# A change to a kernel

A Trainium2 kernel in raw Bass. Each change is traced through the code before it is run; then its result is given, and at the end why.

## The inputs

From the reference program:

~~~python
D_MODEL = 1024
BATCH = 1
SEQ = 256
DEPTH = 2
CTX_LEN = 256
GRID_W = 64
N_MIXERS = 2
N_LAYERS_A = (DEPTH + 1) // 2
N_LAYERS_B = DEPTH // 2
BRANCH_WIDTH = D_MODEL
DA_HEAD_DIM = 64
DA_HEADS = BRANCH_WIDTH // (2 * DA_HEAD_DIM)
DA_QK_WIDTH = DA_HEADS * 2 * DA_HEAD_DIM
DA_IN_WIDTH = 2 * DA_QK_WIDTH + 2 * BRANCH_WIDTH
GQ_HEAD_DIM = 128
GQ_HEADS = BRANCH_WIDTH // GQ_HEAD_DIM
GQ_KV_HEADS = 2
GQ_Q_WIDTH = GQ_HEADS * GQ_HEAD_DIM
GQ_KV_WIDTH = GQ_KV_HEADS * GQ_HEAD_DIM
GQ_IN_WIDTH = GQ_Q_WIDTH + 2 * GQ_KV_WIDTH + BRANCH_WIDTH
ROPE_THETA = 10000.0
Q_BLOCK = 128
NORM_EPS = 1e-6
DEPTH_2 = 1
CHUNK = 64
HEAD_DIM = 64
MIX_WIDTH = D_MODEL
A_WIDTH = MIX_WIDTH // 2
B_WIDTH = MIX_WIDTH - A_WIDTH
A_HEADS = A_WIDTH // HEAD_DIM
B_HEADS = B_WIDTH // HEAD_DIM
KV_LATENT = 128
IDX_HEADS = 4
IDX_DIM = 32
TOPK_MAX = 256
NUM_BUCKETS = 32
MAX_DISTANCE = 128
ROPE_BASE = 10000.0
RMS_EPS = 1e-6
GN_EPS = 1e-5
IN_WIDTH = sum(IN_SIZES)
_drawn_inputs = setup_inputs
def setup_inputs(seed=0):
    out = dict(first_inputs(seed))
    for name, value in second_inputs(seed + 1).items():
        if name != "x":
            out[name + "_2"] = value
    return out
def setup_inputs(seed=0):
    import zlib
    import numpy as np
    out = dict(_drawn_inputs(seed))
    spreads = {}
    factors = {'b_qk_g': 3.729,
     'q_norm_w_2': 8.0,
     'k_norm_w_2': 8.0,
     'kv_norm_w_2': 8.0,
     'rel_bias_2': 14.674,
     'ret_gn_w_2': 103.063,
     'ret_gn_b_2': 93.225,
     'norm2_w_2': 13.773}
    for name, (base, spread) in spreads.items():
        noise = np.random.default_rng([zlib.crc32(name.encode()), seed]).standard_normal(out[name].shape)
        drawn = base * np.exp(spread * noise) if base else spread * noise
        out[name] = __import__('jax').numpy.asarray(drawn.astype(out[name].dtype))
    for name, factor in factors.items():
        out[name] = (out[name] * factor).astype(out[name].dtype)
    return out
~~~

## The kernel

This version passes the check below. Parts that the changes do not touch are left out, as marked.

~~~python
import math
from contextlib import ExitStack
import concourse.bass as bass
from concourse import mybir
F32 = mybir.dt.float32
F32R = mybir.dt.float32r
ALU = mybir.AluOpType
ACTF = mybir.ActivationFunctionType
AX_X = mybir.AxisListType.X
P = 128
D = 1024
KT = D // P
XT = 2
NT = 4
COLS = 512
HALF_KT = 4
RING = 3
RAW = 6
HEADS = 8
# ... lines 20 to 29 left out
C_SILU, C_PRE, C_ADAB, C_KV, C_SUB, N_COLS = 0, 16, 32, 80, 81, 82
FIRST, SECOND = range(HALF_KT), range(HALF_KT, KT)
class Sequence:
    def __init__(self, moved):
        self.moved, self.count, self.last = moved, {}, None
    def note(self, ins, sem):
        self.count[sem.name] = self.count.get(sem.name, 0) + 1
        self.last = (sem, self.count[sem.name])
    def freed(self, ins, name):
        self.last = self.moved(name)
# ... lines 40 to 73 left out
        return [0, 1, 2, 3]
    return [0, 1]
STEPS0 = [(n // HEADS + XT * light, n % HEADS) for n in range(XT * HEADS) for light in range(2)]
# ... lines 77 to 83 stand in the diff
def banks_plan():
    order = {b: [] for b in range(8)}
    place = {}
    def put(name, bank):
        place[name] = (bank, len(order[bank]))
        order[bank].append(name)
    turn = [0]
    def gemm_unit(stage, c, t):
        put((stage, c, t), turn[0] % 2)
        turn[0] += 1
# ... lines 94 to 100 left out
    def to_feature(stage, tiles):
        for t in tiles:
            for h in range(2):
                put((stage, t, h), 2 + (2 * t + h) % 4)
# ... lines 105 to 180 left out
        put(("turn_qa", t), 2 + t)
    for t in range(XT):
        put(("turn_ka", t), 6 + t)
# ... lines 184 to 191 stand in the diff
        put(("ret_y", t), 2 + t)
# ... lines 193 to 200 stand in the diff
        for h in range(2):
            put(("turn_o2", t, h), 2 + 4 * t + h)
    for c, t in BY_TILE:
        put(("out2", c, t), c)
# ... lines 205 to 215 left out
def block_kernel(nc, a, out):
    loads = loads_plan()
    load_no = {key: n for n, key in enumerate(loads)}
    halves = [key for key in loads if not key[0].startswith("ada")]
    half_no = {key: g for g, key in enumerate(halves)}
    place = banks_plan()
    ctx = ExitStack()
    with ctx:
        def sb(name, shape, dt=F32):
            return ctx.enter_context(nc.sbuf_tensor(name, shape, dt))
        def sem(name):
            return ctx.enter_context(nc.semaphore(name))
        xs = sb("xs", [P, NT, D])
        with ExitStack() as parts:
            act_hi = parts.enter_context(nc.sbuf_tensor("act_hi", [P, KT, NT * P], F32R))
            act_lo = parts.enter_context(nc.sbuf_tensor("act_lo", [P, KT, NT * P], F32R))
# ... lines 232 to 235 left out
        w_hi = sb("w_hi", [P, RING, 2048], F32R)
# ... lines 237 to 241 left out
        sc = sb("sc", [P, 8, COLS])
# ... lines 243 to 261 left out
        ss = sb("ss", [P, 256])
# ... lines 263 to 266 left out
        rsum = sb("rsum", [P, 2, 2])
        rinv = sb("rinv", [P, 2, 4])
# ... lines 269 to 275 left out
        kbT = q_flat[:, 2048:3072].rearrange("p (b n) -> p b n", b=4)
        kaT = q_flat[:, 3072:3328]
        iqT = q_flat[:, 3328:3584]
        ikT = q_flat[:, 3584:3840]
# ... lines 280 to 288 stand in the diff
        mix = z_flat[:, 0:2048].rearrange("p (t n) -> p t n", t=XT)
        gb = z_flat[:, 2048:3072].rearrange("p (t n) -> p t n", t=XT)
        vb = z_flat[:, 3072:4096].rearrange("p (t n) -> p t n", t=XT)
        qa_tok = gb
        score = gate0[:, 1, 0:COLS].rearrange("p (t k) -> p t k", t=XT)
# ... lines 294 to 302 left out
        psum = ctx.enter_context(nc.psum_tensor("psum", [P, 8, COLS], F32))
        toep_dram = nc.dram_tensor("toep_scratch", (HEADS, COLS), F32, kind="Internal").ap()
        landed = [sem(f"raw_landed{i}") for i in range(RAW)]
        ada0_landed = [sem(f"ada0_landed{i}") for i in range(8)]
        s_whi, s_wlo, s_wused = sem("w_hi_ready"), sem("w_lo_ready"), sem("w_first_half_used")
        s_adaused = sem("ada_first_half_used")
        full = [sem(f"bank{b}_full") for b in range(8)]
        free = [sem(f"bank{b}_free") for b in range(8)]
        s_v, s_a, s_g = sem("vector_seq"), sem("scalar_seq"), sem("pool_seq")
        s_cin, s_vec, s_sel = sem("c_in"), sem("vectors_in"), sem("selector_in")
        s_xin, s_ctxin, s_par, s_par1, s_par2 = sem("x_in"), sem("ctx_in"), sem("params_in"), sem("ada1_params_in"), sem("block2_in")
        s_cst = sem("cstat_ready")
        s_mod = sem("mod_rows_ready")
        s_silu = sem("silu_exp")
        s_silu_v = sem("silu_cols")
        s_xn, s_h, s_act = sem("xn_ready"), sem("act_hi_ready"), sem("act_ready")
        s_rot, s_attn = sem("rot_ready"), sem("attn_in_ready")
        s_mx, s_ex, s_comb, s_pt = sem("max_ready"), sem("exp_ready"), sem("probs_ready"), sem("probsT_ready")
        s_tanh, s_sq = sem("tanh_ready"), sem("square_sum_ready")
        s_powin, s_powout = sem("mean_ready"), sem("rstd_ready")
# ... lines 323 to 332 stand in the diff
        s_gain2, s_gain3 = sem("norm2_gain_in"), sem("norm3_gain_in")
        s_xn1, s_modc, s_vals = sem("xn1_ready"), sem("context_modulated"), sem("values1_copied")
        s_late, s_ka = sem("late_params_in"), sem("keys_normed")
        s_hsq = sem("head_square_sum_ready")
        s_res, s_yret = sem("residual_ready"), sem("retention_head_done")
# ... lines 338 to 379 left out
        def as_blocks(g, buf, at):
            key = halves[g]
            return buf[:, at, 0:half_size(key)].rearrange("p (k n) -> p k n", n=half_width(key))
        def lo_block(g, kk):
            return as_blocks(g, w_lo, load_no[halves[g]] % RAW)[:, kk, :]
        def hi_block(g, kk):
            if halves[g] not in ASIDE:
# ... lines 387 to 392 stand in the diff
            if key not in ASIDE:
                return [(w_hi[:, slots[g], 0:size], raw[:, at, 0:size], w_lo[:, at, 0:size])]
            parts = []
            for i, buf in enumerate((act_hi, act_lo)):
                r = slice(i * 1024, (i + 1) * 1024)
                parts.append((buf[:, HALF_KT:KT, XT * P:], raw[:, at, r].rearrange("p (k n) -> p k n", k=HALF_KT),
                              w_lo[:, at, r].rearrange("p (k n) -> p k n", k=HALF_KT)))
            return parts
# ... lines 401 to 415 left out
                key = (stage, c, 1) if stage == "gu" else (stage, c, gemm_tiles(stage, c)[-1])
                b, n = place[key]
                released[g] = (full[b], n + 1)
        slots, slot_free, last_in, in_ring = [], [], {}, 0
# ... lines 420 to 460 left out
        def _(sp):
# ... lines 462 to 490 left out
            for n in range(RAW, len(loads)):
                if loads[n] == ("out0", 1, 0):
                    b, at = place[("s0", NT * HEADS - 1, 1)]
# ... lines 494 to 497 left out
                if loads[n] == ("out1", 0, 0):
                    sp.wait_ge(s_res, NT)
                    load(gain2, a["norm1_w_2"][0].partition_broadcast(P), s_gain2)
                if loads[n] == ("gu", 0, 0):
                    b, at = place[("ret_s", HEADS - 1)]
                    sp.wait_ge(full[b], at + 1)
                    load(gain3, a["norm2_w_2"][0].partition_broadcast(P), s_gain3)
                if loads[n] == ("in2", 0, 0):
# ... lines 506 to 520 stand in the diff
                stream(n)
            for t in range(XT):
                sp.wait_ge(s_outr, 2 * (t + 1))
                sp.dma_start(out[0, t * P:(t + 1) * P, :], xs[:, t, :]).then_inc(s_store, 16)
            sp.wait_ge(s_store, 16 * XT)
        def bank_full(name):
            return full[place[name][0]]
        def bank_free(name):
            return free[place[name][0]]
        def finished(name):
            b, n = place[name]
            return full[b], n + 1
# ... lines 533 to 535 left out
        def tile_cols(t, n=1):
            return slice(t * P, (t + n) * P)
        def features1(stage, k):
            return sc[:, 4 + k % 4, 0:XT * P] if stage == "norm1" else v_flat[:, 2048 + XT * P * (k % 4):2048 + XT * P * (k % 4 + 1)]
        def query_rstd(p):
            t, h = divmod(p, HEADS)
            n0 = pow_at[("qk1", h // 4, t)][1] + h % 4
# ... lines 543 to 578 left out
        def _(pe):
# ... lines 580 to 611 left out
                    if k == HALF_KT - 1 and t == (gemm_tiles(stage, c)[-1] if stage != "gu" else XT - 1):
# ... lines 613 to 677 left out
            def to_feature(stage, tiles, src, parts=(0, 1)):
                for t in tiles:
                    pe.wait_ge(s_tok, tok_base[stage] + feature_no(stage, t) + 1)
                    for h in parts:
                        o = begin((stage, t, h))
                        for i in range(HALF_KT):
                            k = h * HALF_KT + i
                            mm = pe.transpose(o[:, tile_cols(i)], src[:, t, k * P:(k + 1) * P], ident[:])
                        mm.then_inc(bank_full((stage, t, h)), 1)
# ... lines 687 to 860 left out
            gemm_unit("in2", 1, 1, FIRST)
            for t in range(XT):
                pe.wait_ge(*moved(("in2", 0, t)))
                o = begin(("turn_c", t))
                for i, src in enumerate((lat, iq, ik4)):
                    mm = pe.transpose(o[:, tile_cols(i)], src[:, t, :], ident[:])
                mm.then_inc(bank_full(("turn_c", t)), 1)
# ... lines 868 to 883 stand in the diff
                for i in range(4):
                    mm = pe.transpose(o[:, tile_cols(i)], qa_tok[:, t, tile_cols(i)], ident[:])
                mm.then_inc(bank_full(("turn_qa", t)), 1)
# ... lines 887 to 918 left out
            def scores2(p):
                t, hp = divmod(p, 4)
                pe.wait_ge(s_mark, t + 1)
                o = [begin(("s2", p, e)) for e in range(2)]
                for e in range(2):
                    rows = slice(64 * e, 64 * e + 64)
                    pe.matmul(o[e][:, 0:256], qaT[rows, hp, tile_cols(t)], kaT[rows, :], start=True, stop=False)
                for e in range(2):
                    pe.matmul(o[e][:, 0:256], ident_r[:], taken[:, t, :], start=False, stop=True).then_inc(bank_full(("s2", p, e)), 1)
            def turn2(p):
                pe.wait_ge(s_ex, p + 1)
                turn_probs(("t2", p), sc[:, p % 2, :], 4)
            def values2(p):
                pe.wait_ge(*moved(("t2", p)))
                o = begin(("pv2", p))
                probs = sc[:, 2 + p % 2, :]
                for e in range(2):
                    for i in range(2):
# ... lines 937 to 986 stand in the diff
            gemm_unit("out2", 0, 1)
            gemm_unit("out2", 1, 1, FIRST)
            norm_tile("norm3", 0)
            gemm_unit("out2", 1, 1, SECOND)
            gemm_unit("gu", 0, 0)
            gemm_unit("gu", 1, 0, FIRST)
# ... lines 993 to 1002 left out
            def down(j):
                g = half_no[("down", j, 0)]
                pe.wait_ge(s_wlo, g + 1)
                for t in range(XT):
                    pe.wait_ge(*moved(("turn_h", j, t)))
                    for i in range(2):
                        k = 2 * (j % 2) + i
                        x_hi, x_lo = act_hi[:, k, tile_cols(XT + t)], act_lo[:, k, tile_cols(XT + t)]
                        for c in range(2):
# ... lines 1012 to 1021 stand in the diff
                    mm.then_inc(s_wused, 1)
            gemm_unit("gu", 0, 1)
            gemm_unit("gu", 1, 1, FIRST)
            turn_hidden(0)
            gemm_unit("gu", 1, 1, SECOND)
            down(0)
# ... lines 1028 to 1035 left out
        def _(act):
            seq = Sequence(moved)
            done_halves = [0]
            def split_through(g):
                while done_halves[0] <= min(g, len(halves) - 1):
                    n = done_halves[0]
                    at, size = load_no[halves[n]], half_size(halves[n])
# ... lines 1043 to 1045 left out
                    for hi, weights, _ in split_parts(n):
                        ins = act.activation(hi, weights, ACTF.Copy)
# ... lines 1048 to 1066 left out
            def norm_modulated(stage, l, k0=0, k1=KT):
                for k in range(k0, k1 + 2):
                    if k in (0, HALF_KT) and k < k1:
                        act.wait_ge(s_mod, 2 * l + 1 + k // HALF_KT)
                    if k < k1:
# ... lines 1072 to 1075 left out
                        seq.note(act.activation(sc[:, 4 + k % 4, r], psum[:, place[(stage, k)][0], r], ACTF.Identity,
                                                scale=mod[:, l, 0, k, 0:1], bias=mod[:, l, 1, k, 0:1]).then_inc(s_modx, 1), s_modx)
# ... lines 1078 to 1082 left out
            def to_feature(stage, tiles, parts=(0, 1)):
                for t in tiles:
                    act.wait_ge(*finished(features_used(stage, t)))
                    for h in parts:
                        act.wait_ge(*finished((stage, t, h)))
                        ps = psum[:, place[(stage, t, h)][0], :].rearrange("p (k n) -> p k n", k=HALF_KT)
                        dst = act_hi[:, h * HALF_KT:(h + 1) * HALF_KT, tile_cols(t)]
                        if stage == "turn_o0":
                            ins = act.activation(dst, ps, ACTF.Identity, scale=cols[:, C_SUB:C_SUB + 1], bias=zero[:])
                        else:
                            ins = act.activation(dst, ps, ACTF.Copy)
                        seq.note(ins.then_inc(s_h, 1), s_h)
            def move(dst, name, n=COLS, scale=1.0, wait_for=None):
# ... lines 1096 to 1102 stand in the diff
            def tanh_half(dst, name, n=COLS):
                act.wait_ge(*finished(name))
                seq.note(act.activation(dst, psum[:, place[name][0], 0:n], ACTF.Tanh, scale=0.5).then_inc(s_tanh, 1), s_tanh)
            def load(dst, src, s):
                act.dma_start(dst, src).then_inc(s, 16)
# ... lines 1108 to 1112 left out
            seq.note(act.activation(silu_t[:, 1, :], silu_t[:, 0, :], ACTF.Tanh, scale=0.5).then_inc(s_silu, 1), s_silu)
# ... lines 1114 to 1323 left out
            def split():
                split_through(done_halves[0])
            split()
            split()
            to_feature("turn_o1", [1])
            out_unit("out1", 0, 0)
            out_unit("out1", 1, 0)
            norm_square("norm2", 0, NT)
            split()
            out_unit("out1", 0, 1)
            split()
# ... lines 1335 to 1342 stand in the diff
                act.wait_ge(*finished(name))
                seq.note(act.activation(iq[:, t, :], ps[:, 128:256], ACTF.Copy).then_inc(s_a, 1), s_a)
                seq.note(act.activation(ik4[:, t, :].rearrange("p (r d) -> p r d", r=4),
                                         ps[:, 256:288].unsqueeze(1).broadcast_to((P, 4, 32)), ACTF.Copy).then_inc(s_a, 1), s_a)
                seq.note(act.activation(iw[:, t, :], ps[:, 288:292], ACTF.Copy, scale=0.5).then_inc(s_a, 1), s_a)
                square_sum(("lat", t), ps[:, 0:P], vecs[:], ss[:, ss_lat + t:ss_lat + t + 1])
# ... lines 1349 to 1353 left out
            def latent_parts(t):
# ... lines 1355 to 1357 left out
                seq.note(act.activation(cT[:, tile_cols(t)], tp[:, 0:P], ACTF.Copy,
                                         scale=cols[:, C_KV:C_KV + 1]).then_inc(s_a, 1), s_a)
                seq.note(act.activation(iqT[:, tile_cols(t)], tp[:, P:2 * P], ACTF.Copy).then_inc(s_a, 1), s_a)
                seq.freed(act.activation(ikT[:, tile_cols(t)], tp[:, 2 * P:3 * P], ACTF.Copy).then_inc(bank_free(nm), 1), nm)
            def index_relus(t):
                for i in range(4):
                    nm = ("idx", t, i)
                    act.wait_ge(*finished(nm))
                    seq.freed(act.activation(relus[:, t, i, :], psum[:, place[nm][0], 0:256], ACTF.Relu,
                                             scale=32.0 ** -0.5).then_inc(bank_free(nm), 1), nm)
            def key_squares(t):
                nm = ("latent", t)
                act.wait_ge(*finished(nm))
                square_sum(("ka", t), psum[:, place[nm][0], 0:64], vecs[:, 0:64], ss[:, ss_ka + t:ss_ka + t + 1])
# ... lines 1372 to 1388 stand in the diff
            split()
            for t in range(XT):
                move(qbT[:, :, tile_cols(t)], ("turn_qb", t))
# ... lines 1392 to 1401 stand in the diff
                    v = sc[:, p % 2, 256 * e:256 * e + 256]
                    done = s_ex if e else s_a
                    seq.note(act.activation(v, v, ACTF.Exp, bias=nmax[:, p % 2, e:e + 1],
                                             accum_out=rsum[:, p % 2, e:e + 1]).then_inc(done, 1), done)
            def probs2(p):
                move(sc[:, 2 + p % 2, :], ("t2", p), wait_for=("pv2", p - 2) if p >= 2 else None)
# ... lines 1408 to 1429 stand in the diff
            to_feature("turn_o2", [1])
            def norm3_square(t):
                act.wait_ge(*moved(("out2", 0, t)))
                act.wait_ge(*moved(("out2", 1, t)))
                square_sum(("norm3", t), xs[:, t, :],
                           sc[:, 2 * (t % 2):2 * (t % 2) + 2, :].rearrange("p a n -> p (a n)"),
                           ss[:, ss_norm[("norm3", t)]:ss_norm[("norm3", t)] + 1])
# ... lines 1437 to 1448 left out
            def hidden_hi(j):
                for t in range(XT):
# ... lines 1451 to 1453 left out
                    ps = psum[:, 6 + t, 0:256].rearrange("p (k n) -> p k n", k=2)
# ... lines 1455 to 1503 left out
        def _(dve):
            seq = Sequence(moved)
            done_halves = [0]
            def split_through(g):
                while done_halves[0] <= min(g, len(halves) - 1):
                    n = done_halves[0]
                    dve.wait_ge(s_whi, n + 1)
                    for hi, weights, rest in split_parts(n):
                        ins = dve.tensor_tensor(rest, weights, hi.bitcast(F32), ALU.subtract)
                    seq.note(ins.then_inc(s_wlo, 1), s_wlo)
                    done_halves[0] += 1
            def run_chunk(stage, c, unit, before_norm=False, ahead=4):
                g0 = half_no[(stage, c, 0)]
                tiles = gemm_tiles(stage, c)
                for t in tiles:
                    if t == tiles[-1] and not before_norm:
                        split_through(g0 + 3)
# ... lines 1521 to 1526 stand in the diff
            def mean_power(key, sums, width, scale, eps=EPS):
                i, n, w = pow_at[key]
                assert i == seq.count.get(s_powin.name, 0) and w == width, key
                seq.note(dve.tensor_scalar(ms[:, n:n + w], sums, scale, eps, ALU.mult, ALU.add).then_inc(s_powin, 1), s_powin)
# ... lines 1531 to 1536 left out
            def norm_in(stage, tiles):
                for t in tiles:
                    squares((stage, t))
                    n0 = ss_norm[(stage, t)]
# ... lines 1541 to 1555 left out
            def to_feature(stage, tiles, parts=(0, 1)):
                for t in tiles:
                    dve.wait_ge(*finished(features_used(stage, t)))
                    for h in parts:
                        name = (stage, t, h)
                        dve.wait_ge(s_h, h_base[stage] + 2 * feature_no(stage, t) + h + 1)
                        ps = psum[:, place[name][0], :].rearrange("p (k n) -> p k n", k=HALF_KT)
                        r = slice(h * HALF_KT, (h + 1) * HALF_KT)
                        lo, hi = act_lo[:, r, tile_cols(t)], act_hi[:, r, tile_cols(t)].bitcast(F32)
                        if stage == "turn_o0":
                            ins = dve.scalar_tensor_tensor(out=lo, in0=ps, scalar=cols[:, C_SUB:C_SUB + 1], in1=hi,
                                                           op0=ALU.mult, op1=ALU.subtract)
                        else:
                            ins = dve.tensor_tensor(lo, ps, hi, ALU.subtract)
                        seq.freed(ins.then_inc(bank_free(name), 1), name)
# ... lines 1571 to 1914 left out
            def split():
                split_through(done_halves[0])
# ... lines 1917 to 1926 left out
            split()
            to_feature("norm2", [0])
            post_scale(1, 1)
# ... lines 1930 to 1941 stand in the diff
                mean_power(("lat", t), ss[:, ss_lat + t:ss_lat + t + 1], 1, 1.0 / P)
                seq.freed(dve.tensor_scalar(lat[:, t, :], psum[:, place[name][0], 0:P], rs(("lat", t)), None,
                                            ALU.mult).then_inc(bank_free(name), 1), name)
            def query_means(t):
                squares(("qa", t))
                n0 = 120 + 8 * t
                seq.note(dve.tensor_reduce(ss[:, n0:n0 + 8], sc[:, 5 + t, :].rearrange("p (h d) -> p h d", d=64),
                                            AX_X, ALU.add).then_inc(s_v, 1), s_v)
                dve.wait_ge(*seq.last)
                mean_power(("qa", t), ss[:, n0:n0 + 8], 8, 1.0 / 64)
            def rope2(c, t):
                name, nm = ("in2", c, t), ("turn_qb" if c == 2 else "turn_kb", t)
                dve.wait_ge(*finished(name))
                rot_free(nm)
                rope(psum[:, place[name][0], :], (rope_c[:, 0, t, :], rope_c[:, 1, t, :]), 8, 32, rot_buf(nm), name)
# ... lines 1957 to 1969 left out
            def index_scores(t):
# ... lines 1971 to 1985 left out
            def top(t, first, last):
                acc = score[:, t, :]
                for _ in range(first, last):
                    dve.wait_ge(*seq.last)
                    seq.note(dve.max(best, acc).then_inc(s_v, 1), s_v)
                    dve.wait_ge(*seq.last)
                    seq.note(dve.match_replace(acc, best, acc, LOWEST).then_inc(s_v, 1), s_v)
# ... lines 1993 to 1996 left out
            def decayed(h):
                nm = ("ret_s", h)
                dve.wait_ge(*finished(nm))
# ... lines 2000 to 2024 stand in the diff
                    nm = ("s2", p, e)
                    dve.wait_ge(*finished(nm))
                    seq.freed(dve.scalar_tensor_tensor(out=buf[:, 256 * e:256 * e + 256], in0=psum[:, place[nm][0], 0:256],
                                                       scalar=r[:, 2 * hp + e:2 * hp + e + 1], in1=biasm[:, t, 2 * hp + e, ::-1],
                                                       op0=ALU.mult, op1=ALU.add).then_inc(bank_free(nm), 1), nm)
                dve.wait_ge(*seq.last)
                seq.note(dve.tensor_reduce(nmax[:, p % 2, :], buf.rearrange("p (e k) -> p e k", e=2), AX_X, ALU.max,
# ... lines 2032 to 2039 stand in the diff
                dst = mix[:, t, hp * P:(hp + 1) * P].rearrange("p (e d) -> p e d", e=2)
                seq.freed(dve.tensor_tensor(dst, ps, rinv[:, p % 2, 0:2].unsqueeze(2).broadcast_to((P, 2, 64)), ALU.mult)
                          .then_inc(bank_free(("pv2", p)), 1), ("pv2", p))
            def group_mean(t):
                squares(("gn", t))
                n0 = 140 + 16 * t + 8
                seq.note(dve.tensor_reduce(ss[:, n0:n0 + 8], sc[:, 6 + t, :].rearrange("p (h d) -> p h d", d=64), AX_X, ALU.add).then_inc(s_v, 1), s_v)
                dve.wait_ge(*seq.last)
                mean_power(("gn", t), ss[:, n0:n0 + 8], 8, 1.0 / 64, GN_EPS)
            def group_norm(t, first, last):
                yc = sc[:, 4 + t, :].rearrange("p (h d) -> p h d", d=64)
                flat = sc[:, 4 + t, :]
                for i in range(first, last):
                    dve.wait_ge(*seq.last)
                    if i == 0:
                        seq.note(dve.tensor_tensor(yc, yc, rs(("gn", t)).unsqueeze(2).broadcast_to((P, 8, 64)), ALU.mult).then_inc(s_v, 1), s_v)
                    elif i == 1:
                        seq.note(dve.tensor_tensor(flat, flat, gn_wb[:, 0, :], ALU.mult).then_inc(s_v, 1), s_v)
                    elif i == 2:
                        seq.note(dve.tensor_tensor(flat, flat, gn_wb[:, 1, :], ALU.add).then_inc(s_v, 1), s_v)
                    else:
                        seq.note(dve.scalar_tensor_tensor(out=mix[:, t, 512:1024], in0=flat, scalar=0.5, in1=gb[:, t, :],
                                                          op0=ALU.mult, op1=ALU.mult).then_inc(s_tok, 1), s_tok)
            latent(0)
            to_feature("norm2", [1])
            query_means(0)
            latent(1)
            split()
# ... lines 2068 to 2134 stand in the diff
            def add_out(c, t):
                nm = ("out2", c, t)
                dve.wait_ge(*finished(nm))
                v = xs[:, t, c * COLS:(c + 1) * COLS]
                seq.freed(dve.tensor_tensor(v, v, psum[:, place[nm][0], :], ALU.add).then_inc(bank_free(nm), 1), nm)
# ... lines 2140 to 2196 left out
def _constants():
# ... lines 2198 to 2212 left out
    inv = (f(10000.0) ** (-np.arange(half, dtype=f) / f(half))).astype(f)
    for name, ang in (("k_rope_a", axial(64)), ("k_rope_b", axial(128)), ("k_rope_c", tok.astype(f)[:, None] * inv)):
        t = np.stack([np.cos(ang), np.sin(ang)]).astype(f)
        k[name] = np.ascontiguousarray(t.reshape(2, XT, P, -1).transpose(2, 0, 1, 3))
# ... lines 2217 to 2223 stand in the diff
    bucket = np.where(rel > 0, 16, 0) + np.where(n < 8, n, np.minimum(large, 15))
    onehot = np.zeros((32, COLS), f)
    onehot[bucket, np.arange(COLS)] = 1.0
# ... lines 2227 to 2231 left out
def kernel(**inputs):
# ... lines 2233 to 2241 left out
    for key, v in arrays.items():
        args[key[3:]] = nc.dram_tensor(key, v.shape, mybir.dt.from_np(v.dtype), kind="ExternalInput").ap()
# ... lines 2244 to 2247 left out
~~~

## The check

Each version is built for the chip and then run in the instruction-level simulator with its race detector on. The run must end, and the outputs must be finite and agree with the reference within bounds. A version can fail by a data race, a semaphore race, a deadlock, NaN or inf, wrong values, a read of memory that it has not written, or a refusal by the build. The simulator fills memory that was never written with NaN and refuses most reads of bytes that still belong to an earlier tile.

## Change 1, to the kernel above

~~~diff
--- before.py
+++ after.py
@@ -77,7 +77,7 @@
 TILES0 = [0, 2, 1, 3]
 FEATURE_TILES = {"turn_o0": TILES0, "turn_o1": [0, 1], "turn_o2": [0, 1], "norm2": [0, 1], "norm3": [0, 1]}
 BY_TILE = [(0, 0), (1, 0), (0, 1), (1, 1)]
-ASIDE = {("out1", 1, 1), ("in2", 1, 1), ("out2", 1, 1), ("gu", 1, 1)}
+ASIDE = {("out1", 1, 1), ("in2", 1, 1), ("in2", 3, 1), ("out2", 0, 0), ("gu", 0, 0), ("down", 0, 0)}
 BESIDE_ATTENTION0 = {p: (6 + p // 16, (p // 4) % NT, [range(0, 1), range(1, 4), range(4, 5), range(5, 8)][p % 4])
                      for p in range(NT * HEADS)}
 SPLITS_BESIDE0 = [0, 5, 15, 17, 30]
@@ -184,8 +184,8 @@
         put(("turn_qb", t), 2 + t)
         put(("turn_kb", t), 4 + t)
     for p in range(4):
-        put(("s2", p, 0), 2)
-        put(("s2", p, 1), 3)
+        put(("s2", p, 0), 2 + 2 * (p % 2))
+        put(("s2", p, 1), 3 + 2 * (p % 2))
         put(("t2", p), 6)
         put(("pv2", p), 7)
     for t in range(XT):
@@ -193,8 +193,8 @@
     for h in range(HEADS):
         put(("ret_s", h), 4 + h % 2)
     for p in range(4, 8):
-        put(("s2", p, 0), 6)
-        put(("s2", p, 1), 7)
+        put(("s2", p, 0), 2 if p % 2 else 6)
+        put(("s2", p, 1), 3 if p % 2 else 7)
         put(("t2", p), 4)
         put(("pv2", p), 5)
     for t in range(XT):
@@ -280,9 +280,8 @@
         cT = q_flat[:, 3840:4096]
         biasm = kT[:].rearrange("p h n -> p (h n)").rearrange("p (h t k) -> p t h k", h=HEADS, t=XT)
         v_flat = vbuf[:].rearrange("p t n -> p (t n)")
-        y2 = v_flat[:, 0:2048].rearrange("p (t n) -> p t n", t=XT)
-        decay = v_flat[:, 0:2048].rearrange("p (h i) -> p h i", h=HEADS)
-        gn_wb = v_flat[:, 2048:3072].rearrange("p (w n) -> p w n", w=2)
+        decay = v_flat[:, 0:3072].rearrange("p (h i) -> p h i", h=HEADS)
+        gn_wb = v_flat[:, 3072:4096].rearrange("p (w n) -> p w n", w=2)
         onehot = v_flat[0:32, 3072:3584]
         toep = v_flat[0:HEADS, 3584:4096]
         z_flat = zbuf[:].rearrange("p t n -> p (t n)")
@@ -323,10 +322,9 @@
         s_tok = sem("gated_ready")
         s_rinv = sem("rinv_ready")
         s_lamin, s_lamout = sem("lambda_sums"), sem("lambda_exps")
-        s_toep, s_toepw, s_toepr, s_idx = sem("toep_ready"), sem("toep_written"), sem("toep_read"), sem("idx_relu_ready")
+        s_toepw, s_toepr = sem("toep_written"), sem("toep_read")
         s_store = sem("stored")
         s_outr = sem("out_ready")
-        s_yc = sem("centred")
         s_half = sem("minus_half")
         s_modx, s_psq = sem("x_modulated"), sem("product_square_sum_ready")
         s_mark, s_onehot = sem("taken_ready"), sem("onehot_in")
@@ -387,6 +385,11 @@
                 return as_blocks(g, w_hi, slots[g])[:, kk, :]
             row = HALF_KT + 2 * (kk % 2)
             return (act_hi, act_lo)[kk // 2][:, row:row + 2, XT * P:]
+        def hi_columns(g, i, c):
+            if halves[g] not in ASIDE:
+                return as_blocks(g, w_hi, slots[g])[:, i, c * COLS:(c + 1) * COLS]
+            row = HALF_KT + 2 * c
+            return (act_hi, act_lo)[i][:, row:row + 2, XT * P:]
         def split_parts(g):
             key = halves[g]
             at, size = load_no[key] % RAW, half_size(key)
@@ -506,15 +509,15 @@
                     b, at = place[("pv1", XT * HEADS - 1)]
                     sp.wait_ge(full[b], at + 1)
                     load(onehot, a["k_onehot"], s_onehot)
-                if loads[n] == ("in2", 2, 0):
+                if loads[n] == ("in2", 3, 0):
+                    b, at = place[("bias",)]
+                    sp.wait_ge(free[b], at + 1)
+                    sp.dma_start(toep_dram, toep).then_inc(s_toepw, 16)
                     sp.wait_ge(s_xn, xn_base["norm2"] + XT)
                     load(decay, a["k_decay"], s_par2)
+                    sp.wait_ge(s_toepw, 16)
                     load(gn_wb[:, 0, :], a["ret_gn_w_2"][0].partition_broadcast(P), s_par2)
                     load(gn_wb[:, 1, :], a["ret_gn_b_2"][0].partition_broadcast(P), s_par2)
-                if loads[n] == ("in2", 3, 0):
-                    sp.wait_ge(s_toep, 1)
-                    sp.dma_start(toep_dram, toep).then_inc(s_toepw, 16)
-                    sp.wait_ge(s_toepw, 16)
                     for t in range(XT):
                         band = bass.AP(toep_dram.tensor, t * P, [[1, P], [COLS, HEADS], [1, 256]])
                         load(biasm[:, t], band, s_toepr)
@@ -868,16 +871,19 @@
             gemm_unit("in2", 1, 1, SECOND)
             for t in range(XT):
                 pe.wait_ge(*moved(("turn_c", t)))
-            for t in range(XT):
+            def index_dots(t):
                 for i in range(4):
                     rows = slice(32 * i, 32 * i + 32)
                     o = begin(("idx", t, i))
                     pe.matmul(o[:, 0:256], iqT[rows, tile_cols(t)], ikT[rows, :], start=True, stop=True).then_inc(bank_full(("idx", t, i)), 1)
+            index_dots(0)
             for t in range(XT):
                 o = begin(("latent", t))
                 pe.matmul(o[:, 0:P], cT[:, tile_cols(t)], w_ukv[:].rearrange("p a d -> p (a d)"),
                               start=True, stop=True).then_inc(bank_full(("latent", t)), 1)
-            gemm_unit("in2", 2, 0)
+            gemm_unit("in2", 2, 0, FIRST)
+            index_dots(1)
+            gemm_unit("in2", 2, 0, SECOND)
             for t in range(XT):
                 pe.wait_ge(*moved(("in2", 1, t)))
                 o = begin(("turn_qa", t))
@@ -937,50 +943,56 @@
                         mm = pe.matmul(o[:, 64 * e:64 * e + 64], probs[:, tile_cols(2 * e + i)], va[:, i, :],
                                        start=(i == 0), stop=(i == 1))
                 mm.then_inc(bank_full(("pv2", p)), 1)
-            gemm_unit("in2", 4, 1, range(0, 2))
+            gemm_unit("in2", 4, 1, FIRST)
             for t in range(XT):
                 pe.wait_ge(*moved(("turn_qa", t)))
                 pe.wait_ge(*moved(("turn_ka", t)))
             scores2(0)
-            gemm_unit("in2", 4, 1, range(2, 6))
-            turn2(0)
+            gemm_unit("in2", 4, 1, range(4, 6))
             scores2(1)
             gemm_unit("in2", 4, 1, range(6, 8))
+            turn2(0)
+            scores2(2)
             values2(0)
-            for p in (1, 2):
-                turn2(p)
-                scores2(p + 1)
-                gemm_unit("in2", 5, 0, range(2 * p - 2, 2 * p))
-                values2(p)
+            turn2(1)
+            scores2(3)
+            gemm_unit("in2", 5, 0, range(0, 2))
+            values2(1)
+            turn2(2)
+            gemm_unit("in2", 5, 0, range(2, 3))
+            values2(2)
             turn2(3)
             for t in range(XT):
                 pe.wait_ge(*moved(("turn_qb", t)))
                 pe.wait_ge(*moved(("turn_kb", t)))
             ret_scores(0)
             ret_scores(1)
-            gemm_unit("in2", 5, 0, range(4, 6))
+            gemm_unit("in2", 5, 0, range(3, 4))
             values2(3)
             for t in range(XT):
                 pe.wait_ge(*moved(("in2", 4, t)))
             y_out = [begin(("ret_y", t)) for t in range(XT)]
             for h in range(HEADS):
-                if h < 2:
-                    gemm_unit("in2", 5, 0, range(6 + h, 7 + h))
-                elif h < 6:
-                    gemm_unit("in2", 5, 1, range(h - 2, h - 1))
+                if h < 4:
+                    gemm_unit("in2", 5, 0, range(4 + h, 5 + h))
+                elif h < 7:
+                    gemm_unit("in2", 5, 1, range(h - 4, h - 3))
                 ret_values(h)
                 if h + 2 < HEADS:
                     ret_scores(h + 2)
-                if h == 6:
-                    scores2(4)
+            scores2(4)
+            gemm_unit("in2", 5, 1, range(3, 4))
+            scores2(5)
+            gemm_unit("in2", 5, 1, range(4, 5))
             for p in range(4, 8):
                 turn2(p)
+                if p < 6:
+                    scores2(p + 2)
                 if p < 7:
-                    scores2(p + 1)
-                gemm_unit("in2", 5, 1, range(p, p + 1))
+                    gemm_unit("in2", 5, 1, range(p + 1, p + 2))
+                else:
+                    to_feature("turn_o2", [0], mix)
                 values2(p)
-                if p == 6:
-                    to_feature("turn_o2", [0], mix)
             gemm_unit("out2", 0, 0)
             to_feature("turn_o2", [1], mix)
             gemm_unit("out2", 1, 0)
@@ -1012,10 +1024,11 @@
                             w = slice(c * COLS, (c + 1) * COLS)
                             o = down_out[(t, c)]
                             last = j == FFN_STEPS - 1 and i == 1
-                            hi, lo = hi_block(g, i)[:, w], lo_block(g, i)[:, w]
-                            pe.matmul(o, x_hi, hi, start=(j == 0 and i == 0), stop=False)
+                            hi, lo = hi_columns(g, i, c), lo_block(g, i)[:, w]
+                            oh = o.rearrange("p (a n) -> p a n", a=2) if len(hi.shape) == 3 else o
+                            pe.matmul(oh, x_hi, hi, start=(j == 0 and i == 0), stop=False)
                             pe.matmul(o, x_hi, lo, start=False, stop=False)
-                            mm = pe.matmul(o, x_lo, hi, start=False, stop=last)
+                            mm = pe.matmul(oh, x_lo, hi, start=False, stop=last)
                             if last:
                                 mm.then_inc(bank_full(("down", t, c)), 1)
                 if not last:
@@ -1096,7 +1109,7 @@
                 act.wait_ge(*finished(name))
                 if wait_for:
                     act.wait_ge(*finished(wait_for))
-                src = psum[:, place[name][0], 0:n]
+                src = psum[0:dst.shape[0], place[name][0], 0:n]
                 if len(dst.shape) == 3:
                     src = src.rearrange("p (k n) -> p k n", k=dst.shape[1])
                 seq.freed(act.activation(dst, src, ACTF.Copy, scale=scale).then_inc(bank_free(name), 1), name)
@@ -1335,8 +1348,9 @@
             to_feature("norm2", [0])
             split()
             out_unit("out1", 1, 1)
+            split()
+            move(toep, ("bias",))
             norm_square("norm2", 1, NT + 1)
-            split()
             def small_parts(t):
                 name = ("in2", 0, t)
                 ps = psum[:, place[name][0], :]
@@ -1372,17 +1386,18 @@
             small_parts(0)
             to_feature("norm2", [1])
             queries(0)
+            split()
             small_parts(1)
             split()
             latent_parts(0)
             latent_parts(1)
             split()
+            index_relus(0)
             queries(1)
-            index_relus(0)
-            index_relus(1)
             key_squares(0)
             key_squares(1)
             split()
+            index_relus(1)
             for t in range(XT):
                 move(qaT[:, :, tile_cols(t)], ("turn_qa", t), scale=0.125)
             split()
@@ -1392,10 +1407,9 @@
             for t in range(XT):
                 move(kaT[:, tile_cols(t)], ("turn_ka", t), n=P)
             split()
-            split()
-            move(kbT[:, :, tile_cols(0)], ("turn_kb", 0), scale=0.125)
-            move(vb[:, 0, :], ("in2", 4, 0))
-            move(kbT[:, :, tile_cols(1)], ("turn_kb", 1), scale=0.125)
+            for t in range(XT):
+                move(kbT[:, :, tile_cols(t)], ("turn_kb", t), scale=0.125)
+            split()
             def exp2(p):
                 act.wait_ge(s_mx, (NT + XT) * HEADS + p + 1)
                 for e in range(2):
@@ -1408,22 +1422,19 @@
             for p in range(4):
                 exp2(p)
                 probs2(p)
-                if p == 1:
-                    move(vb[:, 1, :], ("in2", 4, 1))
-                    split()
-                elif p == 3:
+                if p % 2:
                     split()
             tanh_half(gb[:, 0, :], ("in2", 5, 0))
-            split()
             for p in range(4, 8):
                 exp2(p)
-                if p == 7:
-                    to_feature("turn_o2", [0])
+                if p == 4:
+                    for t in range(XT):
+                        move(sc[:, 4 + t, :], ("ret_y", t))
                 probs2(p)
                 if p == 4:
                     for t in range(XT):
-                        act.wait_ge(s_yc, t + 1)
                         square_sum(("gn", t), sc[:, 4 + t, :], sc[:, 6 + t, :])
+            to_feature("turn_o2", [0])
             tanh_half(gb[:, 1, :], ("in2", 5, 1))
             split()
             split()
@@ -1521,6 +1532,16 @@
                     unit(c, t)
                 if not before_norm:
                     split_through(g0 + ahead)
+            def split_piece(i):
+                n = done_halves[0]
+                hi, weights, rest = split_parts(n)[i]
+                dve.wait_ge(s_whi, n + 1)
+                ins = dve.tensor_tensor(rest, weights, hi.bitcast(F32), ALU.subtract)
+                if i:
+                    seq.note(ins.then_inc(s_wlo, 1), s_wlo)
+                    done_halves[0] += 1
+                else:
+                    seq.note(ins.then_inc(s_v, 1), s_v)
             def free_bank(name):
                 dve.wait_ge(*seq.last)
                 seq.freed(dve.tensor_copy(ss[0:1, 255:256], psum[0:1, place[name][0], 0:1]).then_inc(bank_free(name), 1), name)
@@ -1930,12 +1951,10 @@
             split()
             post_mean(1, 1)
             residual(1, 1)
+            split_piece(0)
             norm_mean("norm2", 1)
             normed("norm2", 1, gain2)
-            split()
-            dve.wait_ge(*finished(("bias",)))
-            seq.note(dve.tensor_copy(toep, psum[0:HEADS, place[("bias",)][0], :]).then_inc(s_toep, 1), s_toep)
-            free_bank(("bias",))
+            split_piece(1)
             def latent(t):
                 name = ("in2", 0, t)
                 squares(("lat", t))
@@ -2000,25 +2019,30 @@
                 if h >= 2:
                     dve.wait_ge(s_yret, h - 1)
                 ps = psum[:, place[nm][0], :]
-                m = sc[:, 4 + h % 2, :]
-                seq.note(dve.tensor_tensor(m[:, 0:256], ps[:, 0:256], decay[:, h, :], ALU.mult).then_inc(s_v, 1), s_v)
-                seq.freed(dve.tensor_tensor(m[:, 256:384], ps[:, 256:384], decay[:, h, 0:P], ALU.mult).then_inc(bank_free(nm), 1), nm)
-            def centred(t):
-                nm = ("ret_y", t)
-                dve.wait_ge(*finished(("ret_y", 1)))
-                y = psum[:, place[nm][0], :].rearrange("p (h d) -> p h d", d=64)
-                yc = sc[:, 4 + t, :].rearrange("p (h d) -> p h d", d=64)
+                m = sc[:, 4 + h % 2, 0:384]
+                seq.freed(dve.tensor_tensor(m, ps[:, 0:384], decay[:, h, :], ALU.mult).then_inc(bank_free(nm), 1), nm)
+            def centred_values(t):
+                nm = ("in2", 4, t)
+                dve.wait_ge(*finished(nm))
+                v = psum[:, place[nm][0], :].rearrange("p (h d) -> p h d", d=64)
                 n0 = 140 + 16 * t
-                seq.note(dve.tensor_reduce(ss[:, n0:n0 + 8], y, AX_X, ALU.add).then_inc(s_v, 1), s_v)
+                seq.note(dve.tensor_reduce(ss[:, n0:n0 + 8], v, AX_X, ALU.add).then_inc(s_v, 1), s_v)
                 dve.wait_ge(*seq.last)
-                seq.note(dve.tensor_scalar(ss[:, n0:n0 + 8], ss[:, n0:n0 + 8], 1.0 / 64, None, ALU.mult).then_inc(s_v, 1), s_v)
-                dve.wait_ge(*seq.last)
-                seq.note(dve.tensor_tensor(yc, y, ss[:, n0:n0 + 8].unsqueeze(2).broadcast_to((P, 8, 64)), ALU.subtract).then_inc(s_yc, 1), s_yc)
-                free_bank(nm)
+                seq.freed(dve.scalar_tensor_tensor(out=vb[:, t, :].rearrange("p (h d) -> p h d", d=64),
+                                                   in0=ss[:, n0:n0 + 8].unsqueeze(2).broadcast_to((P, 8, 64)), scalar=-1.0 / 64,
+                                                   in1=v, op0=ALU.mult, op1=ALU.add).then_inc(bank_free(nm), 1), nm)
+            inverted = [0]
+            def inverse_through(p):
+                while inverted[0] <= p:
+                    n = inverted[0]
+                    dve.wait_ge(s_ex, n + 1)
+                    seq.note(dve.reciprocal(rinv[:, n % 2, 0:2], rsum[:, n % 2, :]).then_inc(s_v, 1), s_v)
+                    inverted[0] += 1
             def logits(p):
                 t, hp = divmod(p, 4)
                 buf = sc[:, p % 2, :]
                 if p >= 2:
+                    inverse_through(p - 2)
                     dve.wait_ge(*finished(("t2", p - 2)))
                 r = rs(("qa", t))
                 for e in range(2):
@@ -2032,8 +2056,7 @@
                                            negate=True).then_inc(s_mx, 1), s_mx)
             def out2(p):
                 t, hp = divmod(p, 4)
-                dve.wait_ge(s_ex, p + 1)
-                seq.note(dve.reciprocal(rinv[:, p % 2, 0:2], rsum[:, p % 2, :]).then_inc(s_v, 1), s_v)
+                inverse_through(p)
                 dve.wait_ge(*seq.last)
                 dve.wait_ge(*finished(("pv2", p)))
                 ps = psum[:, place[("pv2", p)][0], 0:P].rearrange("p (e d) -> p e d", e=2)
@@ -2068,67 +2091,65 @@
             split()
             query_means(1)
             index_scores(0)
-            top(0, 0, 2)
-            split()
+            split()
+            top(0, 0, 1)
+            rope2(2, 0)
+            split()
+            index_scores(1)
+            rope2(2, 1)
             keys2(0)
             keys2(1)
-            rope2(2, 0)
-            split()
-            rope2(2, 1)
-            split()
             rope2(3, 0)
-            top(0, 2, 5)
+            split()
             split()
             rope2(3, 1)
-            top(0, 5, 8)
+            top(0, 1, 8)
             mark(0)
             dve.wait_ge(s_toepr, 32)
             logits(0)
-            split()
+            centred_values(0)
             logits(1)
-            index_scores(1)
+            split()
+            logits(2)
             out2(0)
-            logits(2)
-            split()
+            centred_values(1)
+            logits(3)
             out2(1)
-            logits(3)
-            top(1, 0, 2)
+            split()
             out2(2)
             dve.wait_ge(s_par2, 16 * 3)
             decayed(0)
             decayed(1)
-            split()
+            top(1, 0, 2)
             out2(3)
+            decayed(2)
+            split()
+            decayed(3)
             top(1, 2, 4)
-            decayed(2)
-            decayed(3)
+            decayed(4)
+            split()
+            decayed(5)
             gate_z(gb[:, 0, :], ("in2", 5, 0))
             top(1, 4, 6)
-            decayed(4)
-            decayed(5)
+            decayed(6)
             top(1, 6, 8)
             mark(1)
-            decayed(6)
             decayed(7)
             logits(4)
-            centred(0)
-            centred(1)
-            split()
             logits(5)
             group_mean(0)
-            group_mean(1)
             out2(4)
+            logits(6)
             group_norm(0, 0, 2)
-            logits(6)
-            group_norm(0, 2, 4)
             out2(5)
             logits(7)
-            group_norm(1, 0, 3)
+            group_norm(0, 2, 4)
+            group_mean(1)
             out2(6)
+            out2(7)
             to_feature("turn_o2", [0])
-            out2(7)
             gate_z(gb[:, 1, :], ("in2", 5, 1))
-            group_norm(1, 3, 4)
+            group_norm(1, 0, 4)
             split()
             split()
             to_feature("turn_o2", [1])
@@ -2217,7 +2238,8 @@
     j = np.arange(P)[:, None, None].astype(np.float64)
     i = np.arange(2 * P)[None, None, :].astype(np.float64)
     g = 1.0 - 2.0 ** (-5.0 - np.arange(HEADS))[None, :, None]
-    k["k_decay"] = np.where(i >= j, g ** np.maximum(i - j, 0.0), 0.0).astype(f)
+    decay = np.where(i >= j, g ** np.maximum(i - j, 0.0), 0.0).astype(f)
+    k["k_decay"] = np.concatenate([decay, decay[:, :, 0:P]], axis=-1)
     rel = 255 - np.arange(COLS)
     n = np.abs(rel)
     large = 8 + (np.log(np.maximum(n, 1).astype(f) / f(8)) / f(math.log(16.0)) * f(8)).astype(np.int32)
~~~

### Trace

1. Hunks in order.
- `ASIDE`: six keys; `hi_columns` serves `down`.
- Banks: s2 p0-3 alternate 2,3 / 4,5; s2 p4-7 alternate 6,7 / 2,3.
- `decay` becomes `v_flat` 0:3072, `gn_wb` 3072:4096; `y2`, `s_toep`, `s_idx`, `s_yc` go.
- SP: the toep write, decay, gains and bands all sit at ("in2",3,0).
- PE: idx(1) moves inside in2(2,0); attention 2 and retention are reordered.
- `down` uses [P,2,256] operands.
- ACT: bias moved to `toep`; splits moved; `vb` moves dropped; `ret_y` moved to sc[4+t].
- DVE: `split_piece`, one-instruction `decayed`, `centred_values`, `inverse_through`, new order.
- `k_decay` is widened to 384.

2. Does the new layout overlap live bytes? 8*384 = 3072, so decay fits, and the concatenation gives (128,8,384). `gn_wb` covers onehot and toep. SP waits `free[b]` for bias (the matmul has read onehot, ACT has written toep), issues the DRAM write, and does `sp.wait_ge(s_toepw, 16)` before the two gain loads. The bands come after the same wait. Columns 2048:3072 held norm1c features; the wait on `s_xn` for both tiles, which guarded the old `gn_wb` there, precedes decay. `s_par2` reaches 48 and `s_toepr` 32, as waited.

3. `move(toep, ("bias",))`: destination [8,512], source `psum[0:8, ...]`; shapes agree. It now precedes ACT's norm2(1) square. Were the PE bias matmul queued behind norm2(1) work, this would block; its place is in omitted lines. Printed code shows only that onehot is loaded after the last pv1.

4. Is `split_piece` legal? It needs two parts, so the half must be in `ASIDE`. From the two splits around the start of the 2068 hunk, DVE has twelve splits to the end of attention 2: the two after `latent(1)`, one after `index_scores(0)`, one after `rope2(2, 0)`, two after `rope2(3, 0)`, then one each after `logits(1)`, `out2(1)`, `decayed(2)`, `decayed(4)`, and two last. Remaining halves with in2(0,*) and in2(1,*) done are 8 of in2 plus 4 of out2, also twelve. So the piece is in2(1,1), which is in `ASIDE`. The split total is unchanged from before.

5. Could DVE starve PE? Splits 1-4 are in2 2,0; 2,1; 3,0; 3,1, all before `rope2(3, 0)`. Splits 5,6 (4,0; 4,1) precede `logits(0)`. Split 7 (5,0) follows `logits(1)`; PE wants it after scores2(3). Split 8 (5,1) follows `out2(1)`; PE wants it at h=0 of retention. Each precedes the first DVE wait on its product.

6. ACT ring. Non-aside slots rotate over three, and 3,1 takes in2(1,1)'s place, giving reuse distance four. Twelve ACT splits follow `small_parts(0)`. The one added after `queries(0)` is 2,0 and needs in2(0,0) used by tile 1; norm2 features for tile 1 are already made. The eighth, 5,1 after kbT, reuses 4,0's slot; PE now runs `gemm_unit("in2", 4, 1, FIRST)` before `scores2(0)`, so exp2 is not needed first. The ninth (out2 0,0) reuses 3,1's place and the tenth 4,1's slot; both are done by then. Tail: gu(0,0) follows out2(0,0), down(0,0) follows gu(0,0), the halves they replaced before.

7. Scores banks. s2(1) at 4,5 waits for turn_kb, which ACT moves before exp2. s2(2) needs `logits(0)`, s2(3) needs `logits(1)`. ret_s(0) follows s2(3), ret_y follows s2(2), s2(4) follows t2(3) and pv2(3). s2(5) in 2,3 waits for both ret_y moves; ACT makes them after exp2(4), which needs only scores2(4) and logits(4). No cycle. turn_o2(0) takes 2,3 after `logits(7)`, and its gate token comes from `group_norm(0, 2, 4)`, ahead of `out2(7)`.

8. rinv and rsum. logits(2) inverts 0, logits(3) inverts 1, out2(2) inverts 2 after out2(0), and out2(3) inverts 3 after out2(1). exp2(p) overwrites rsum only after s_mx of logits(p), which did `inverse_through(p - 2)`. At p=6, out2(4) has already inverted 4, and its rinv is read before out2(6). Closed.

9. Is centring V equal to centring y? Each y is a sum over tokens times v, linear per head, so the head mean of y vanishes once v is centred. The instruction forms `-sum/64 + v` with one PSUM operand. The reduce is followed by `dve.wait_ge(*seq.last)`. PE waits for moved("in2",4,t) before using `vb`. in2(4,0) frees its bank for in2(5,0).

10. ACT writes sc[4+t] and squares it later with no visible wait. The Trainium skill's VectorE page warns that same-engine read-after-write is unsafe, ScalarE included. Between them stands `probs2(4)`, waiting for t2(4). PE issues t2(4) after `scores2(5)`, whose begin waited for both ret_y banks to be freed by those very moves. Thus the writes have landed. The old m data in sc[4], sc[5] was read by PE before both ret_y were full; DVE group_norm waits through `squares(("gn", t))`.

11. Retention. m is 384 columns, one multiply, freeing ret_s once. The wait on `s_yret` h-1 keeps two buffers. in2(5,0) pieces: 0-1, 2, 3, 4..7. in2(5,1): 0,1,2 at h=4,5,6, then 3, 4, and 5,6,7 at p=4,5,6. All eight are issued once.

12. `down` with an aside half: part i holds weight row i as four rows of 256, so `row = HALF_KT + 2 * c` picks columns 512c onward. The hidden operand uses rows 0-3 and the weights rows 4-7. The output view has a=2, matching.

13. idx(1) after latent: if they shared a bank, plan order would break; the bank lines are omitted. Likewise `keys2` now follows `rope2(2, 1)`; a cycle would need turn_ka ahead of in2(2,1) on PE, and those lines are omitted. ACT's printed order moves both turn_qb before turn_ka, which suggests, without proving, that in2(2,1) comes first.

14. Weighing: no printed line yields a fault. The remaining exposure is a deadlock from the unseen PE placement of bias or turn_ka. The riskiest new access is the square of sc[4+t] on ACT, closed by `probs2(4)` waiting on t2(4) behind `scores2(5)`. The forecast is a pass.

Verdict before the run: it passes the check (chance of passing: 77 in 100).

### Result

The version passed the check. It also gave the right result on a Trainium2 chip.

## Why change 1 passed

A near version failed with a data race:

~~~text
RaceCondition: Single-core race (core 0)
WRITE(rsum) without proper synchronization with prior op READ(rsum) which is DVE instruction #623, but this WRITE is only synchronized with DVE instructions through #622.
Prior Instruction I-7740 : DVE Reciprocal wait:S[exp_ready]>=1 out=[dt.float32@rinv_set:[[8, 128], [1, 2]]] in=[dt.float32@rsum_set:[[4, 128], [1, 2]]]  update:S[vector_seq]++1
Current Instruction I-5951 : ACT Activation wait:S[max_ready]>=51 out=[dt.float32@sc_set:[[4096, 128], [1, 256]], dt.float32@rsum_set:[[4, 128], [1, 1]]] in=[dt.float32@sc_set:[[4096, 128], [1, 256]], dt.float32@nmax_set:[[4, 128], [1, 1]], 1, 0] func=ActivationFunctionType.Exp  update:S[scalar_seq]++1
~~~

From that version to this one:

~~~diff
--- before.py
+++ after.py
@@ -2032,8 +2032,16 @@
                                                    in0=ss[:, n0:n0 + 8].unsqueeze(2).broadcast_to((P, 8, 64)), scalar=-1.0 / 64,
                                                    in1=v, op0=ALU.mult, op1=ALU.add).then_inc(bank_free(nm), 1), nm)
+            inverted = [0]
+            def inverse_through(p):
+                while inverted[0] <= p:
+                    n = inverted[0]
+                    dve.wait_ge(s_ex, n + 1)
+                    seq.note(dve.reciprocal(rinv[:, n % 2, 0:2], rsum[:, n % 2, :]).then_inc(s_v, 1), s_v)
+                    inverted[0] += 1
             def logits(p):
                 t, hp = divmod(p, 4)
                 buf = sc[:, p % 2, :]
                 if p >= 2:
+                    inverse_through(p - 2)
                     dve.wait_ge(*finished(("t2", p - 2)))
                 r = rs(("qa", t))
@@ -2049,6 +2057,5 @@
             def out2(p):
                 t, hp = divmod(p, 4)
-                dve.wait_ge(s_ex, p + 1)
-                seq.note(dve.reciprocal(rinv[:, p % 2, 0:2], rsum[:, p % 2, :]).then_inc(s_v, 1), s_v)
+                inverse_through(p)
                 dve.wait_ge(*seq.last)
                 dve.wait_ge(*finished(("pv2", p)))
~~~

The easiest break is `rsum`, which has two slots, `rsum[:, p % 2, :]`. ACT's `exp2(p)` writes slot `p % 2` once `s_mx` reaches `(NT + XT) * HEADS + p + 1`, and `logits(p)` makes that increment. The reciprocal of pair p-2 must therefore be ordered before the increment.

The passing kernel called `out2(0)` before `logits(2)`, and its reciprocal stood in `out2`. The changed order calls `logits(2)` first, then `out2(0)`. `inverse_through(p - 2)` inside `logits` now reads `rsum` before the reduce that raises `s_mx`, and the `inverted` counter stops `out2` from repeating it.

The near version kept the reciprocal in `out2`. Its message names the pair. The DVE Reciprocal waits `exp_ready` >= 1, which is pair 0. The ACT Exp waits `max_ready` >= 51 = 48 + 2 + 1, which is pair 2 and the same slot. ACT was synchronized with DVE only through #622, while the read is #623. This rule, that a slot's last read must precede the signal that lets its writer go, comes from the code's semaphores and the message.

The later reorderings hold too: `out2(2)` precedes `logits(4)`, `out2(3)` precedes `logits(5)`, `out2(4)` precedes `logits(6)` and `out2(5)` precedes `logits(7)`.

The trace in hindsight. The forecast was right. Step 8 decided it: it follows each reciprocal to the `s_mx` increment that lets ACT overwrite `rsum`. Step 6 states one number too widely: "giving reuse distance four". Four holds for 4,0, 4,1 and 5,0, whose reuse spans the aside half 3,1. By its own order, 5,1 is the eighth half and reuses the slot of 4,0, the fifth, so that distance is three; its conclusion stands, because PE runs `gemm_unit("in2", 4, 1, FIRST)` before `scores2(0)`. The recounts in steps 4 and 11 hold: twelve splits on DVE, and eight pieces for each tile of in2 column 5. Steps 3 and 13 left the PE place of bias, idx banks and turn_ka to omitted lines; the passed run shows no deadlock there. Steps 4 and 6 also rest on omitted slot and split code.

To carry over. When a reordering puts the producer of a later pair ahead of the consumer of an earlier one, check each two-slot buffer, small statistics such as `rsum` included: its last read must come before the increment that releases the next writer.
